# A change to a kernel

A Trainium2 kernel in raw Bass. Each change is traced through the code before it is run; then its result is given, and at the end why.

## The inputs

From the reference program:

~~~python
D_MODEL = 1024
BATCH = 1
SEQ = 512
DEPTH = 2
DEC_BATCH = 8
DEC_SEQ = 1
PAST_LEN = 4096
PAGE_SIZE = 128
N_EVEN = (DEPTH + 1) // 2
N_ODD = DEPTH // 2
D_PLE = 256
D_FF = 4 * D_MODEL
RMS_EPS = 1e-6
GN_EPS = 1e-5
CHUNK = 128
A_HEADS = 8
A_HD = 64
A_W = A_HEADS * A_HD
A_DECAY_LORA = 64
A_AAA_LORA = 64
A_GATE_LORA = 128
A_SHIFT_W = 3 * A_W + A_DECAY_LORA + A_AAA_LORA + A_GATE_LORA
A_SPLITS = [A_W, 2 * A_W, 3 * A_W, 3 * A_W + A_DECAY_LORA, 3 * A_W + A_DECAY_LORA + A_AAA_LORA]
A_LN_EPS = 64e-5
B_HEADS = 4
B_HD = 128
B_W = B_HEADS * B_HD
B_CONV = 4
B_IN_W = 4 * B_W + 2 * B_HEADS
B_SPLITS = [B_W, 2 * B_W, 3 * B_W, 4 * B_W, 4 * B_W + B_HEADS]
MIX0_IN = A_SHIFT_W + B_IN_W
MIX0_OUT = A_W + B_W
C_HEADS = 4
C_DK = 256
C_DV = 512
C_OUT_W = C_HEADS * C_DV
C_IN_W = 2 * C_HEADS * C_DK + 2 * C_OUT_W
ROPE_BASE = 10000.0
kernel_name = 'rwkv7_mlstm_retention_hybrid_step'
~~~

The reference program's inputs, by name, type and shape:

~~~text
x_prompt: float32 [1, 512, 1024]
x_sample: float32 [8, 1, 1024]
state_rwkv_shift: float32 [1, 8, 1792]
state_rwkv_S: float32 [1, 8, 8, 64, 64]
state_mlstm_conv: float32 [1, 8, 3, 1024]
state_mlstm_C: float32 [1, 8, 4, 128, 128]
state_mlstm_n: float32 [1, 8, 4, 128]
state_mlstm_m: float32 [1, 8, 4]
state_ret_S: float32 [1, 8, 4, 256, 512]
p_prompt: float32 [2, 1, 512, 256]
p_sample: float32 [2, 8, 1, 256]
norm_g: float32 [2, 4, 1024]
ffn_up: float32 [2, 1024, 4096]
ffn_down: float32 [2, 4096, 1024]
ple_gate: float32 [2, 1024, 1024]
ple_proj: float32 [2, 256, 1024]
mix0_w_in: float32 [1, 1024, 3848]
rw_mu: float32 [1, 1792]
rw_w0: float32 [1, 512]
rw_w2: float32 [1, 64, 512]
rw_a0: float32 [1, 512]
rw_a2: float32 [1, 64, 512]
rw_g2: float32 [1, 128, 512]
rw_kk: float32 [1, 512]
rw_ka: float32 [1, 512]
rw_rk: float32 [1, 8, 64]
rw_ln: float32 [1, 512]
ml_conv_w: float32 [1, 4, 1024]
ml_conv_b: float32 [1, 1024]
ml_i_bias: float32 [1, 4]
ml_f_bias: float32 [1, 4]
ml_gn: float32 [1, 512]
mix0_w_out: float32 [1, 1024, 1024]
ret_w_in: float32 [1, 1024, 6144]
ret_gn: float32 [1, 2048]
ret_w_out: float32 [1, 2048, 1024]
~~~

## The kernel

This version passes the check below. Parts that the changes do not touch are left out, as marked.

~~~python
from contextlib import ExitStack
from itertools import zip_longest
import numpy as np
import concourse.bass as bass
from concourse import mybir
F32 = mybir.dt.float32
F32R = mybir.dt.float32r
ALU = mybir.AluOpType
ACT = mybir.ActivationFunctionType
P = 128
D = 1024
KD = D // P
TP = 512
NS = 8
T = TP + NS
# ... lines 16 to 20 left out
L = 128
NG = TP // L
SUB = 64
AH, AHD = 8, 64
BH, BHD = 4, 128
CH, CDK, CDV = 4, 256, 512
NA = 14
NB = 16
NB1 = NB + 1
RMS_EPS = 1e-6
GN_EPS = 1e-5
A_LN_EPS = 64e-5
C0 = float(np.exp(-0.5))
# ... lines 34 to 36 left out
    at, out = 0, {}
# ... lines 38 to 40 left out
    return out, at
VEC, NVEC = columns([
    ("norm_g", 64), ("mu", NA), ("w0", 4), ("a0", 4), ("kk", 4), ("ka", 4), ("rk", 4), ("rln", 4),
    ("cw", 32), ("cb", 8), ("mgn", 4), ("rgn", 16), ("ib", 1), ("fb", 1), ("m", NS),
    ("shift", NA * NS), ("conv", 8 * 3 * NS), ("n", BH * NS), ("pad", KD * 36), ("w2a2", 512), ("g2", 512)])
# ... lines 46 to 52 stand in the diff
    def put(name, a):
        at, n = CON[name]
        c[:a.shape[0], at:at + n] = a.reshape(a.shape[0], n)
    i = np.arange(P)
    row, col = i[:, None], i[None, :]
    put("ident", np.eye(P, dtype=f))
    put("ones", np.ones((P, P), f))
    put("mean_d", np.full((P, P), 1.0 / D, f))
    same64 = row // 64 == col // 64
    put("ones64", same64.astype(f))
    put("mean64", same64.astype(f) / f(64))
    put("mean128", np.full((P, P), 1.0 / 128, f))
    put("mean512", np.full((P, P), 1.0 / 512, f))
    r64, c64 = row % SUB, i[None, :SUB]
    near16 = r64 // 16 == c64 // 16
    put("tri16", np.concatenate([near16 & (r64 < c64), near16 & (r64 > c64), r64 <= c64], 1).astype(f))
    put("tri", np.concatenate([r64 < c64, r64 <= c64], 1).astype(f))
    put("near", np.concatenate([(c64 // 16 % 2 == 1) & (r64 // 16 == c64 // 16 - 1),
                                (r64 // 32 % 2 == 1) & (c64 // 32 == r64 // 32 - 1)], 1).astype(f))
    put("ident64", (r64 == c64).astype(f))
    put("reset", np.broadcast_to((col % SUB != 0).astype(f), (P, P)))
    put("neg", np.where(row <= col, 0.0, NEG).astype(f))
# ... lines 75 to 77 left out
    put("sel", sel.reshape(4, -1))
    half = CDK // 2
    pos = np.concatenate([np.arange(TP), np.full(NS, 4096)]).astype(f)
    inv = (f(10000.0) ** (-np.arange(half, dtype=f) / f(half))).astype(f)
    ang = (pos[None, :] * inv[:, None]).astype(f)
    put("cos", np.cos(ang))
    put("sin", np.sin(ang))
    lg = np.log1p(-np.exp2(-5.0 - np.arange(CH)))
# ... lines 86 to 91 stand in the diff
def in_turn(*parts):
    for _ in zip_longest(*parts):
        pass
class Steps:
    def __init__(self, sem, names, base=0):
        self.sem, self.names, self.base, self.at_now = sem, names, base, 0
    def at(self, name, it=0):
        return self.sem, it * len(self.names) + (self.base + self.names.index(name) + 1)
    def step(self, name):
        want = self.names[self.at_now % len(self.names)]
        assert name == want, (name, want)
        self.at_now += 1
        return self.sem, 1
# ... lines 105 to 107 left out
    def take(self, *dims):
        n = int(np.prod(dims))
        for s in self.free:
            if s[2] + n <= s[1]:
                ap = s[0][:, s[2]:s[2] + n]
                s[2] += n
                if len(dims) == 1:
                    return ap
                names = "abcd"[:len(dims)]
                return ap.rearrange(f"p ({' '.join(names)}) -> p {' '.join(names)}",
                                    **{k: d for k, d in zip(names[1:], dims[1:])})
        raise AssertionError(f"no room for {dims}: {[(s[1], s[2]) for s in self.free]}")
# ... lines 120 to 149 left out
def program(nc, stop=None, **dram):
    with ExitStack() as ctx:
# ... lines 152 to 177 left out
        ps = ctx.enter_context(nc.psum_tensor("ps", [P, 8, 512], F32))
        def tiles(t, n=KD, w=T):
# ... lines 180 to 186 left out
        ub = big[:, NA * (T + 1):NA * (T + 1) + NB * T].rearrange("p (k t) -> p k t", t=T)
# ... lines 188 to 194 left out
        def C(name, i=0, n=None):
            a, w = CON[name]
            n = w if n is None else n
            return con[:, a + i:a + i + n]
# ... lines 199 to 238 left out
        def part(name, names_by_engine):
            return {k: Steps(sem(f"{name}_{k}"), v, int(k == "dve")) for k, v in names_by_engine.items()}
        def gemm(pe, name, nk, rhs, before=None):
# ... lines 242 to 299 left out
        def act_rms(act, r):
# ... lines 301 to 303 left out
            nc.scalar.activation(two(rt), ps[:, 4:6, 0:HALF], ACT.Sqrt, bias=RMS_EPS).then_inc(s_rt, 1)
        def dve_rinv(dve, r):
            dve.wait_ge(s_rt, r + 1)
            nc.vector.reciprocal(rb, rt).then_inc(s_rb, 1)
# ... lines 308 to 315 left out
        def act_outproj(act, name, n, out, ahead=None):
            for mt in range(KD):
# ... lines 318 to 323 left out
                nc.scalar.activation(two(out[:, mt, :]), bank(mt % 2), ACT.Copy).then_inc(s_bank, 1)
# ... lines 325 to 332 left out
        def dve_residual(dve, n, out, h, gain, split=None):
            def low(kt):
                lyr, g = split
                if g is None:
                    dve.wait_ge(s_gh, 8 * lyr + kt + 1)
                    nc.vector.tensor_tensor(hl[:, kt, :], h[:, kt, :], hh[:, 8 + kt, :].bitcast(F32),
                                            ALU.subtract).then_inc(s_gl, 1)
                    return
                dve.wait_ge(s_xg, 8 * (2 * lyr + 1) + kt + 1)
                nc.vector.scalar_tensor_tensor(xl[:, kt, :], h[:, kt, :], V("norm_g", g * 8 + kt),
                                               xh[:, kt, :].bitcast(F32), ALU.mult, ALU.subtract).then_inc(s_xl, 1)
# ... lines 344 to 362 left out
        r0 = Space(pieces)
        sho = r0.take(NA, NS + 1)
        cvo = r0.take(8, 11)
        ct = r0.take(NG * BH)
# ... lines 367 to 373 stand in the diff
        rwkv_space = Space([r[0][:, r[2]:] for r in r0.free] + [slot[0][:, :]])
        kkr = pjw[:, :].rearrange("p (j t) -> p j t", j=4)
        ytok = slot[1][:, 0:4 * TP].rearrange("p (g h j n) -> p g h j n", g=NG, h=2, j=2)
        bon_all = slot[1][:, 4 * TP:8 * TP].rearrange("p (j t) -> p j t", j=4)
        ksq = [sqr[1][:, 0:TP], free[:, 2 * T:2 * T + TP]]
        yln = [pjw[:, k * TP:k * TP + TP] for k in range(2)]
        class RwkvBuffers:
            def __init__(self, r, s_first):
# ... lines 382 to 389 left out
                rows = r.take(12 * SUB)
# ... lines 391 to 394 left out
                self.rows = rows.rearrange("p (a n) -> p a n", a=3)
# ... lines 396 to 407 left out
        keyed = Steps(sem("keys_normalised"), ["kkn", "kka"])
        ready_d = [Steps(sem(f"chunk_factors_half{h}"), ["at", "bt", "kt", "rt"]) for h in range(2)]
        ready_a = [Steps(sem(f"chunk_decays_half{h}"), ["p", "q"]) for h in range(2)]
        s_one, s_kk, s_kka, s_kkp = sem("ones_ready"), sem("keys_scaled"), sem("keys_squared"), sem("key_norms")
        def bk(b, n=4):
            return ps[:, b, 0:n * P].rearrange("p (h t) -> p h t", t=P)
        def bc(ap, n):
            return ap.unsqueeze(2).to_broadcast([ap.shape[0], ap.shape[1], n])
        def mid(ap, k):
            return ap.unsqueeze(1).to_broadcast([ap.shape[0], k, ap.shape[1]])
        rw = [{k: Steps(sem(f"rwkv_half{h}_{k}"), names) for k, names in
# ... lines 419 to 436 left out
        rn_c = [Steps(sem(f"rwkv_norm_half{h}"), ["sum", "yc", "sq", "var"]) for h in range(2)]
        ysq = ysq_t[:, :].rearrange("p (k n) -> p k n", n=SUB)
        def dve_chunk_norm(dve, h, g):
# ... lines 440 to 445 left out
            v.scalar_tensor_tensor(y, bc(nsum[:, k], SUB), -1.0 / SUB, y, ALU.mult, ALU.add).then_inc(*rn_c[h].step("yc"))
            yield
            dve.wait_ge(*rn_c[h].at("yc", g))
            if h:
                dve.wait_ge(*rn_c[0].at("var", g))
            elif g:
                dve.wait_ge(*rn_c[1].at("var", g - 1))
            v.tensor_tensor(ysq, y, y, ALU.mult).then_inc(*rn_c[h].step("sq"))
            dve.wait_ge(*rn_c[h].at("sq", g))
            v.tensor_reduce(nvar[:, k], ysq, mybir.AxisListType.X, ALU.add).then_inc(*rn_c[h].step("var"))
            yield
        def dve_rwkv(dve):
            v = nc.vector
            def half(h):
# ... lines 460 to 476 left out
                for g in range(NG):
                    def after(steps, name):
                        dve.wait_ge(*steps.at(name, g))
# ... lines 480 to 490 left out
                    v.tensor_tensor(b.t1, b.ddd[:, :, SUB:2 * SUB], mid(C("ident64"), 4), ALU.add).then_inc(*rd.step("t1"))
# ... lines 492 to 502 left out
                    v.tensor_tensor(b.e8t, heads(ps[:, Y, 0:256]), mid(C("ident64"), 4), ALU.add).then_inc(*rd.step("e8t"))
# ... lines 504 to 533 left out
                    for c in range(2):
# ... lines 535 to 545 left out
                        v.tensor_tensor(S[1 - c], b.xs, b.pp[g % 2][:, :, c, SUB - 1:SUB].to_broadcast([P, 2, SUB]),
                                        ALU.mult).then_inc(*rd.step(["mid", "end"][c]))
# ... lines 548 to 554 left out
            for ones in rows_of_ones:
                v.memset(ones, 1.0).then_inc(s_one, 1)
# ... lines 557 to 566 left out
        def act_rwkv(act):
            a = nc.scalar
            def half(h):
                rd, ra, rp, rl, b = rw[h]["dve"], rw[h]["act"], rw[h]["pe"], rw[h]["pool"], halves_of_heads[h]
                X, Y, W = rw_first(h), rw_first(h) + 2, rw_first(h) + 3
                for g in range(NG):
                    def after(steps, name):
                        act.wait_ge(*steps.at(name, g))
                    after(rd, "ddd")
                    a.activation(b.nn.rearrange("p (q j) n -> p q j n", q=2),
                                 ps[:, X:X + 2, 0:6 * SUB].rearrange("p q (j n) -> p q j n", j=2)[:, :, :, 0:2 * SUB],
                                 ACT.Copy).then_inc(*ra.step("raw"))
                    yield
                    after(rp, "d2")
                    a.activation(b.dq2[:, 0], ps[:, Y, 0:256], ACT.Copy).then_inc(*ra.step("d2"))
                    yield
                    after(rp, "d4")
                    a.activation(b.dq4[:, 0], ps[:, Y, 0:256], ACT.Copy).then_inc(*ra.step("d4"))
                    after(rp, "av")
                    a.activation(b.rows[:, 1:3], ps[:, X + 1, :].rearrange("p (a n) -> p a n", a=2),
                                 ACT.Copy).then_inc(*ra.step("av"))
# ... lines 588 to 593 left out
                    a.activation(b.btk, ps[:, X + 1, :].rearrange("p (a n) -> p a n", a=2),
                                 ACT.Copy).then_inc(*ra.step("bk"))
                    yield
                    after(rp, "t8")
                    a.activation(b.tp8[:, 0], ps[:, Y, 0:256], ACT.Copy).then_inc(*ra.step("t8"))
                    after(rp, "mv")
                    a.activation(b.rows[:, 0], ps[:, X, 0:256], ACT.Copy).then_inc(*ra.step("mv"))
# ... lines 601 to 624 left out
                    def after(steps, name):
                        pool.wait_ge(*steps.at(name, g))
# ... lines 627 to 658 left out
                    def after(steps, name, back=0):
                        pe.wait_ge(*steps.at(name, g - back))
# ... lines 661 to 816 left out
        eight = C("ident")[0:NS, 0:NS]
# ... lines 818 to 820 left out
            def after(steps, name, it=0):
                dve.wait_ge(*steps.at(name, it))
# ... lines 823 to 886 left out
            v.tensor_tensor(xyc, xyc, xr, ALU.mult).then_inc(*sd2.step("yn"))
# ... lines 888 to 894 left out
        def act_rwkv1(act):
            a = nc.scalar
            def after(steps, name, it=0):
                act.wait_ge(*steps.at(name, it))
# ... lines 899 to 907 left out
            a.activation(xy, ps[:, 4, 0:32].rearrange("p (j t) -> p j t", j=4), ACT.Copy).then_inc(*sa.step("y"))
            after(sd2, "yc")
            a.activation(xq, xyc, ACT.Square).then_inc(*sa.step("ysq"))
            after(sp2, "var")
            a.activation(xr, ps[:, 6, 0:32].rearrange("p (j t) -> p j t", j=4), ACT.Sqrt,
                         bias=A_LN_EPS).then_inc(*sa.step("ysd"))
        def pe_rwkv1(pe):
            def after(steps, name, it=0):
                pe.wait_ge(*steps.at(name, it))
            flat = lambda x: x.rearrange("p j t -> p (j t)")
            halves = [slice(64 * par, 64 * par + 64) for par in range(2)]
            for h in range(2):
                pe.wait_ge(*rw[h]["dve"].at("y", NG - 1))
            after(sa, "sq")
            pe.matmul(ps[:, 0, 0:32], C("ones64"), flat(xq), start=True, stop=True).then_inc(*sp_.step("norm"))
# ... lines 923 to 929 left out
            pe.matmul(ps[:, 0, 32:64], C("ones64"), flat(xbo), start=True, stop=True).then_inc(*sp_.step("bonus"))
# ... lines 931 to 952 left out
            pe.matmul(ps[:, 5, 0:32], C("mean64"), flat(xy), start=True, stop=True).then_inc(*sp2.step("mean"))
            after(sa, "ysq")
            pe.matmul(ps[:, 6, 0:32], C("mean64"), flat(xq), start=True, stop=True).then_inc(*sp2.step("var"))
# ... lines 956 to 970 left out
        tl_p, tl_d, tl_a = [Steps(sem(f"mlstm_norm_{k}"), n) for k, n in
# ... lines 972 to 978 left out
        def dve_mlstm(dve):
# ... lines 980 to 984 left out
            for g in range(NG + 1):
                def after(steps, name, back=0):
                    dve.wait_ge(*steps.at(name, g - back))
                front, norm = g < NG, g > 0
                if norm:
                    after(tl_p, "mean", 1)
                    v.tensor_tensor(HB, HB, bk(7), ALU.subtract).then_inc(*tl_d.step("yc"))
                yield
                if front:
# ... lines 994 to 1000 left out
                    v.tensor_tensor(IW, mk(0), bc(mprev, P), ALU.add).then_inc(*md.step("iwa"))
# ... lines 1002 to 1007 left out
                if norm:
                    after(tl_a, "ysd", 1)
                    v.reciprocal(rr, rr).then_inc(*tl_d.step("ri"))
                    after(tl_d, "ri", 1)
                    v.tensor_tensor(rr, rr, idn, ALU.mult).then_inc(*tl_d.step("r"))
                if front:
                    after(mp, "rows")
                    after(ma, "wc")
                    v.tensor_tensor(KH, mk(2), bc(wi, P), ALU.mult).then_inc(*md.step("kh"))
# ... lines 1017 to 1027 left out
                if front:
                    after(mp, "num")
                    v.tensor_tensor(HB, mk(0), ubg(12, g), ALU.mult).then_inc(*md.step("ho"))
                    after(ma, "abs")
                    dve.wait_ge(*row_a.at("en"))
                    v.tensor_tensor(idn, idn, en[:, ds(4 * g, 4)], ALU.max).then_inc(*md.step("dn"))
                    after(md, "dn")
                    v.reciprocal(idn, idn).then_inc(*md.step("id"))
# ... lines 1036 to 1042 left out
        def act_mlstm(act):
            a = nc.scalar
            act.wait_ge(s_cvd, 10)
            for g in range(NG + 1):
                def after(steps, name, back=0):
                    act.wait_ge(*steps.at(name, g - back))
                front, norm = g < NG, g > 0
                if front:
                    if g:
                        after(mp, "st", 1)
                    a.activation(kS, ubg(4, g), ACT.Copy, scale=BHD ** -0.5).then_inc(*ma.step("k"))
                if norm:
                    after(tl_d, "yc", 1)
                    a.activation(SQ, HB, ACT.Square).then_inc(*tl_a.step("ysq"))
                if front:
                    after(mp, "rows")
                    a.activation(vo[:, :, 0:P], mk(3), ACT.Copy).then_inc(*ma.step("vo"))
# ... lines 1060 to 1068 left out
                if norm:
                    after(tl_d, "v", 1)
                    a.activation(rr, rr, ACT.Sqrt, bias=GN_EPS).then_inc(*tl_a.step("ysd"))
                yield
                yield
                if front:
                    after(mp, "den")
                    a.activation(idn, den_ps, ACT.Abs).then_inc(*ma.step("abs"))
                yield
        def pe_mlstm(pe):
            sel = lambda h: C("sel", h * P, P)[0:4]
            pe.wait_ge(s_bank, NB + 2)
            for g in range(NG + 1):
                def after(steps, name, back=0):
                    pe.wait_ge(*steps.at(name, g - back))
# ... lines 1084 to 1090 left out
                if norm:
                    if g == 1:
                        pe.wait_ge(*row_a.at("en"))
                    pe.matmul(bk(7), C("mean128"), HB, start=True, stop=True).then_inc(*tl_p.step("mean"))
                if front:
# ... lines 1096 to 1098 left out
                    for h in range(4):
                        pe.transpose(mk(2)[:, h, :], kS[:, h, :], C("ident"))
                        mm = pe.transpose(mk(3)[:, h, :], ub[:, 8 + h, L * g:L * g + L], C("ident"))
                    mm.then_inc(*mp.step("rows"))
                    for h in range(4):
                        mm = pe.matmul(mk(1)[:, h, :], kS[:, h, :], ub[:, h, ds(L * g, L)], start=True, stop=True)
                    mm.then_inc(*mp.step("sc"))
                yield
                if norm:
                    after(tl_a, "ysq", 1)
                    for h in range(4):
                        mm = pe.matmul(var_ps[:, h:h + 1], SQ[:, h, :], C("mean128", 0, 1), start=True, stop=True)
                    mm.then_inc(*tl_p.step("var"))
                yield
                if norm:
                    after(tl_d, "r", 1)
                    for h in range(4):
                        mm = pe.matmul(bk(7)[:, h, :], rr[:, h:h + 1].to_broadcast([P, P]), C("ident"),
# ... lines 1117 to 1119 left out
                if front:
# ... lines 1121 to 1126 left out
                    mm.then_inc(*mp.step("num"))
                    for h in range(4):
                        pe.matmul(den_ps[:, h:h + 1], PT[:, h, :], C("ones", 0, 1), start=True, stop=False)
                        mm = pe.matmul(den_ps[:, h:h + 1], QI[:, h, :], cn[:, h, P:P + 1], start=False, stop=True)
                    mm.then_inc(*mp.step("den"))
                    for h in range(4):
                        mm = pe.matmul(state_ps(h), KH[:, h, :], vo[:, h, :], start=True, stop=True)
                    mm.then_inc(*mp.step("st"))
# ... lines 1135 to 1152 stand in the diff
            v = nc.vector
            def after(steps, name, it=0):
                dve.wait_ge(*steps.at(name, it))
            yield
            after(na, "bc")
            iw, wi1, en1 = [sb3[:, :, 8 * k:8 * k + 8] for k in range(3)]
            v.scalar_tensor_tensor(khs, ubs(4), BHD ** -0.5, wi1, ALU.mult, ALU.mult).then_inc(*nd.step("kh"))
            v.tensor_tensor(n_new, V("n", 0, 32).rearrange("p (h s) -> p h s", h=4), iw,
                            ALU.mult).then_inc(*nd.step("nw"))
            after(nd, "nw")
# ... lines 1163 to 1202 stand in the diff
            after(nd2, "rinv")
            v.tensor_tensor(hs, hs, ds1, ALU.mult).then_inc(*nd2.step("yn"))
            after(nd2, "yn")
            v.tensor_tensor(ubs(0), hs, bc(V("mgn", 0, 4), NS), ALU.mult).then_inc(*nd2.step("out"))
            yield
        def act_mlstm1(act):
            a = nc.scalar
            def after(steps, name, it=0):
                act.wait_ge(*steps.at(name, it))
            act.wait_ge(*row_d.at("en"))
            a.activation(sr[0:4], sr[0:4], ACT.Exp).then_inc(*na.step("exp"))
            after(np_, "bc")
# ... lines 1215 to 1222 stand in the diff
            a.activation(ua[:, 13, 1:], ua[:, 13, 1:], ACT.Sigmoid).then_inc(s_tn, 1)
            yield
            act.wait_ge(s_shf, 7)
            act.wait_ge(*tl_d.at("out", NG - 1))
            for j in range(4):
                if j >= 2:
                    act.wait_ge(s_kkp, j - 1)
                a.activation(ksq[j % 2], ua[:, 4 + j, 1:TP + 1], ACT.Square, scale=V("kk", j)).then_inc(s_kka, 1)
                if j % 2:
# ... lines 1232 to 1250 stand in the diff
            def after(steps, name, it=0):
                pe.wait_ge(*steps.at(name, it))
# ... lines 1253 to 1263 stand in the diff
                mm = pe.matmul(ps[:, 4, 24 * h:24 * h + 24], C("sel", h * P, P)[0:4], sr[0:4, :],
                               start=True, stop=True)
            mm.then_inc(*np_.step("bc"))
# ... lines 1267 to 1286 stand in the diff
                    square_sums(3)
                yield
# ... lines 1289 to 1309 stand in the diff
            for part_ in parts:
                yield from part_
        s_ev, s_sub, s_shf = sem("in_evacuated"), sem("shift_difference"), sem("shift_mixed")
        s_raw = sem("raw_saved")
# ... lines 1314 to 1318 left out
        RD = ["i", "ib", "f", "fb", "abs", "lf", "zero", "b", "c", "m", "nm", "nmt", "mo", "t", "tm", "iw", "wi",
              "en", "ct"]
        row_d, row_a, row_p = (Steps(sem(f"rows_{k}"), n) for k, n in
                               [("dve", RD), ("act", ["gate", "exp", "ln", "en"]), ("pe", ["ct"])])
        def dve_in0(dve):
# ... lines 1324 to 1327 left out
            with dve.Fori(0, 2) as i:
                for m in range(4):
                    t, s = 4 * i + m, m % 2
                    u = lambda a, b: ub[:, ds(t, 1), a:b].squeeze(1)
# ... lines 1332 to 1335 left out
                    w = lambda j: vec[:, ds(VEC["cw"][0] + 8 * j + t, 1)]
# ... lines 1337 to 1347 left out
            with dve.Fori(0, 2) as i:
                for m in range(4):
                    t = 4 * i + m
                    dve.wait_ge(s_tile, t + 8 + 1)
                    v.tensor_tensor(two(ub[:, ds(t + 8, 1), :].squeeze(1)), bank(m % 2), two(rb),
# ... lines 1353 to 1356 left out
        def dve_rows(dve):
            v = nc.vector
            def after(steps, name):
                dve.wait_ge(*steps.at(name))
            cr, nr, tr = crow[0:4], nmrow[0:4], nmtrow[0:4]
# ... lines 1362 to 1371 left out
            v.scalar_tensor_tensor(er, fr, -1.0, fr, ALU.mult, ALU.max).then_inc(*row_d.step("abs"))
            yield
            after(row_a, "ln")
            v.scalar_tensor_tensor(fr, fr, 0.0, er, ALU.min, ALU.subtract).then_inc(*row_d.step("lf"))
# ... lines 1376 to 1379 left out
            v.tensor_tensor(cr[:, 0:TP], ir[:, 0:TP], er[:, 0:TP], ALU.subtract).then_inc(*row_d.step("c"))
# ... lines 1381 to 1384 left out
            v.tensor_scalar(nr[:, 0:TP], tr[:, 0:TP], -1.0, None, ALU.mult).then_inc(*row_d.step("nm"))
            v.scalar_tensor_tensor(tr[:, 0:TP], er[:, 0:TP], -1.0, tr[:, 0:TP], ALU.mult,
                                   ALU.subtract).then_inc(*row_d.step("nmt"))
# ... lines 1388 to 1394 left out
            v.tensor_tensor(sr[0:4, 0:8], t_, m_, ALU.subtract).then_inc(*row_d.step("iw"))
            v.tensor_tensor(sr[0:4, 8:16], ir[:, TP:], m_, ALU.subtract).then_inc(*row_d.step("wi"))
# ... lines 1397 to 1403 left out
        def act_rows(act):
            a = nc.scalar
            act.wait_ge(*row_d.at("abs"))
            a.activation(er, er, ACT.Exp, scale=-1.0).then_inc(*row_a.step("exp"))
            act.wait_ge(*row_a.at("exp"))
            a.activation(er, er, ACT.Ln, bias=1.0).then_inc(*row_a.step("ln"))
# ... lines 1410 to 1437 left out
        def dve_tiles(dve):
# ... lines 1439 to 1442 left out
            def shift(m):
# ... lines 1444 to 1448 left out
                v.tensor_tensor(d[:, TP:], V("shift", NS * a_, NS), ua[:, a_, TP + 1:], ALU.subtract).then_inc(s_sub, 1)
# ... lines 1450 to 1467 left out
            v.tensor_scalar(omka, V("ka", 0, 4), -1.0, 1.0, ALU.mult, ALU.add).then_inc(s_one, 1)
# ... lines 1469 to 1486 left out
        def pool_in0(pool):
            with pool.Fori(0, 4) as i:
                for s in range(2):
                    t = 2 * i + s
                    pool.wait_ge(s_bank, t + 3)
                    nc.gpsimd.tensor_copy(cvo[:, ds(t, 1), :].squeeze(1),
                                          ub[:, ds(t, 1), TP - 3:].squeeze(1)).then_inc(s_raw, 1)
# ... lines 1494 to 1496 left out
        def act_in0(act):
            a = nc.scalar
            act.wait_ge(s_vec, 16)
            with act.Fori(0, 2) as i:
                for m in range(4):
# ... lines 1502 to 1505 left out
                    a.activation(ub[:, ds(t, 1), :].squeeze(1), acc[m % 2], ACT.Silu).then_inc(s_cvd, 1)
# ... lines 1507 to 1510 left out
            a.activation(ub[:, 12:16, :], ub[:, 12:16, :], ACT.Sigmoid).then_inc(*row_a.step("gate"))
        def act_tiles(act):
# ... lines 1513 to 1519 left out
            act.wait_ge(*nd2.at("rinv"))
            a.activation(sdummy, sdummy, ACT.Sigmoid)
            for j in range(4):
                act.wait_ge(s_lp, 2 * j + 1)
                a.activation(two(sig[:, j, :]), pair(j, 0), ACT.Sigmoid, bias=V("w0", j)).then_inc(s_lc, 1)
                act.wait_ge(s_lp, 2 * j + 2)
                a.activation(two(aa[:, j, :]), pair(j, 1), ACT.Sigmoid, bias=V("a0", j)).then_inc(s_lc, 1)
# ... lines 1527 to 1529 left out
                a.activation(factor[j][:, 0:TP], aa[:, j, 0:TP], ACT.Identity, scale=V("ka", j),
                             bias=omka[:, j:j + 1]).then_inc(s_tb, 1)
# ... lines 1532 to 1534 left out
            act.wait_ge(s_cum, 4 * NG)
            for h in range(2):
                act_decays(act, h, 0)
            for j in range(4):
                act.wait_ge(s_lp, 8 + j + 1)
                a.activation(two(gg[:, j, :]), ps[:, 4 + 2 * (j % 2):6 + 2 * (j % 2), 0:HALF],
                             ACT.Copy).then_inc(s_lc, 1)
        def pe_tiles(pe):
# ... lines 1543 to 1548 left out
            def all_tiles():
                hi, lo_ = part_of(xh), part_of(xl)
                for m in range(NA):
                    pe.wait_ge(s_bank, NB1 + m + (2 if m else 0))
                    pe.wait_ge(s_wl, NB1 + m + 1)
                    for kt in range(KD):
                        at = slice(kt * P, (kt + 1) * P)
# ... lines 1556 to 1561 left out
                            yield
            tiles_ = all_tiles()
            def last(r):
                for _ in range(plan[r] - (plan[r - 1] if r else 0)):
                    next(tiles_)
# ... lines 1567 to 1573 stand in the diff
            for j in range(4):
                if j == 1:
                    pe.wait_ge(*nd2.at("out"))
                if j >= 2:
                    pe.wait_ge(s_lc, 2 * j - 2)
                w = V("w2a2", j * P, P)
                for hf in range(2):
                    for n, r in enumerate([slice(0, 64), slice(64, P)]):
                        mm = pe.matmul(ps[:, 4 * (j % 2) + 2 * n + hf, 0:HALF], w[r], ua[r, 12, cols(hf)],
                                       start=True, stop=True)
# ... lines 1584 to 1596 stand in the diff
                for hf in range(2):
                    mm = pe.matmul(ps[:, 4 + 2 * (j % 2) + hf, 0:HALF], V("g2", j * P, P), ua[:, 13, cols(hf)],
                                   start=True, stop=True)
                mm.then_inc(s_lp, 1)
# ... lines 1601 to 1603 left out
        hole_c = con[:, CON["tri16"][0]:CON["rmask"][0]]
# ... lines 1605 to 1610 left out
        qz = r4_.take(8, NS, NS)
# ... lines 1612 to 1632 left out
        re = part("ret", dict(
            pe=["sc", "vr", "o", "st", "yt"],
            dve=["kt", "pt", "qd", "bn", "ag", "ri", "nm", "s"],
            act=["vt", "sd", "yn", "yo"]))
        ep, ed, ea = re["pe"], re["dve"], re["act"]
        e1 = {k: sem(f"ret1_{k}") for k in ("pe", "dve", "act")}
        ep1 = Steps(e1["pe"], ["yt"])
        ed1 = Steps(e1["dve"], ["bn", "ag", "ri", "nm", "y0", "y1", "y2", "y3", "x", "g", "low0", "low1"])
# ... lines 1641 to 1644 left out
        B_K, B_V, B_O, B_S, B_Y = 2, 3, 4, 5, 7
# ... lines 1646 to 1655 left out
        def dve_qkv(dve):
            v = nc.vector
            t0, base = GEMMS["qkv"][1], CHUNKS["qkv"]
            with dve.Fori(0, 4) as i:
                for pair in range(2):
# ... lines 1661 to 1672 left out
                    v.tensor_tensor(p1, x1, C("cos"), ALU.mult).then_inc(s_rope, 1)
                    v.tensor_tensor(p2, x2, C("sin"), ALU.mult).then_inc(s_rope, 1)
                    dve.wait_ge(s_rope, 16 * i + (n + 3))
                    v.tensor_tensor(y(0), p1, p2, ALU.subtract).then_inc(s_rope, 1)
                    dve.wait_ge(s_rope, 16 * i + (n + 4))
                    v.tensor_tensor(p1, x1, C("sin"), ALU.mult).then_inc(s_rope, 1)
                    v.tensor_tensor(p2, x2, C("cos"), ALU.mult).then_inc(s_rope, 1)
# ... lines 1680 to 1700 left out
        def dve_gate_low(dve, m):
            n = TP if m < 8 else T
            dve.wait_ge(s_yh, m + 1)
            nc.vector.tensor_tensor(hl[:, m, 0:n], hid[:, 16 + m, 0:n], hh[:, hh_at(m), 0:n].bitcast(F32),
                                    ALU.subtract).then_inc(s_yl, 1)
        def dve_ret(dve):
            v = nc.vector
            v.memset(ps[:, B_Y, :], 0.0)
            v.memset(qz, 0.0).then_inc(s_qz, 1)
            dve.wait_ge(s_qz, 1)
            for h in range(CH):
                for kk in range(2):
                    for b4 in range(2):
                        put = v.tensor_copy(qz[:, 2 * h + kk, 4 * b4:4 * b4 + 4, 2 * h + b4],
                                            hid[:, 2 * h + kk, TP + 4 * b4:TP + 4 * b4 + 4])
            put.then_inc(s_qz, 1)
            for s in range(STEPS):
                h, g, at = place(s)
                def after(steps, name, back=0):
                    dve.wait_ge(*steps.at(name, s - back))
# ... lines 1721 to 1731 left out
                v.tensor_scalar(kTk[s % 2], ps[:, B_K, 0:256], C("kdec", h, 1), None, ALU.mult).then_inc(*ed.step("kt"))
                v.tensor_tensor(PR[s % 2], ps[:, B_K, 256:384], C("rmask", h * P, P), ALU.mult).then_inc(*ed.step("pt"))
                v.tensor_tensor(QD[s % 2], hid[:, 2 * h:2 * h + 2, at], mid(C("qdec", h * P, P), 2),
                                ALU.mult).then_inc(*ed.step("qd"))
# ... lines 1736 to 1742 left out
                v.reciprocal(sdev[s % 2], sdev[s % 2]).then_inc(*ed.step("ri"))
# ... lines 1744 to 1773 left out
            v.reciprocal(sdS, sdS).then_inc(*ed1.step("ri"))
# ... lines 1775 to 1777 left out
            for m in range(4, 16):
                dve_gate_in(dve, m)
                dve_low(dve, c_q, 32 + m + 2)
                if m == 6:
                    dve.wait_ge(*ep1.at("yt"))
                    for e in range(4):
                        rows = ps[:, B_O, e * P:(e + 1) * P].rearrange("p (j n) -> p j n", j=4)[:, :, 0:8]
                        rows = rows.rearrange("p j (h c) -> p h c j", h=4)
                        y = hid[:, 16:32, TP:].rearrange("p (h e) (c j) -> p e h c j", e=4, c=2)[:, e]
                        for c in range(2):
                            put = v.tensor_copy(y[:, :, c], rows[:, :, c])
                        put.then_inc(*ed1.step(f"y{e}"))
                    dve.wait_ge(*ed1.at("y3"))
                    v.tensor_tensor(ysx, hid[:, 16:24, TP:], bc(V("rgn", 0, 8), NS), ALU.mult).then_inc(*ed1.step("x"))
                dve_gate_mult(dve, m)
                dve_gate_low(dve, m)
                if m == 8:
# ... lines 1795 to 1797 left out
                    for a in range(2):
                        v.tensor_tensor(by_half(hl[:, 0:8, TP:])[:, a], by_half(ysg)[:, a],
                                        hh_first(a).bitcast(F32), ALU.subtract).then_inc(*ed1.step(f"low{a}"))
# ... lines 1801 to 1803 left out
        def act_gate_high(act, m):
            n = TP if m < 8 else T
            act.wait_ge(s_yg, m + 1)
            nc.scalar.activation(hh[:, hh_at(m), 0:n], hid[:, 16 + m, 0:n], ACT.Copy).then_inc(s_yh, 1)
        def act_ret(act):
            a = nc.scalar
            act.wait_ge(s_rope, 65)
            a.activation(ks, hid[:, 8:16, TP:], ACT.Copy, scale=CDK ** -0.5).then_inc(s_ks, 1)
            def decay(s):
                act.wait_ge(s_rin[s % 2], 16 * (s // 2 + 1))
                r = ring[:, 4 * (s % 2):4 * (s % 2) + 4, :]
                a.activation(r, r, ACT.Copy, scale=CDEC_ONE[s // NG]).then_inc(s_dec, 1)
            for s in range(STEPS):
                h, g, at = place(s)
                def after(steps, name):
                    act.wait_ge(*steps.at(name, s))
# ... lines 1820 to 1845 left out
                a.activation(YN[s % 2], ps[:, B_O, :], ACT.Identity, scale=sdev[s % 2],
                             bias=nmu[s % 2]).then_inc(*ea.step("yn"))
# ... lines 1848 to 1890 left out
                def after(steps, name, back=0):
                    pe.wait_ge(*steps.at(name, s - back))
# ... lines 1893 to 1971 left out
        def pe_chunk(pe, base, c, i, par, x, lo, start, stop, waits=None):
# ... lines 1973 to 1992 left out
            def tile(m, i=0, waits=None):
                pe.wait_ge(s_bank, (t0 + m + 1) + 4 * i)
                pe_chunk(pe, CHUNKS[name], m, i, m % 2, hi, lo, True, True, waits).then_inc(s_tile, 1)
# ... lines 1996 to 2406 left out
def lay_out(i):
# ... lines 2408 to 2418 left out
    def put(name, a, rows=P):
        at, n = VEC[name]
        vec[:rows, at:at + n] = np.asarray(a).reshape(rows, n)
# ... lines 2422 to 2434 left out
    na, nb = NA * P, (NA + NB) * P
# ... lines 2436 to 2486 left out
~~~

## The check

Each version is built for the chip and then run in the instruction-level simulator with its race detector on. The run must end, and the outputs must be finite and agree with the reference within bounds. A version can fail by a data race, a semaphore race, a deadlock, NaN or inf, wrong values, a read of memory that it has not written, or a refusal by the build. The simulator fills memory that was never written with NaN and refuses most reads of bytes that still belong to an earlier tile.

## Change 1, to the kernel above

~~~diff
--- before.py
+++ after.py
@@ -46,7 +46,7 @@
 CON, NCON = columns([
     ("mean_d", P), ("ident", P), ("ones", P), ("ones64", P), ("mean64", P), ("mean128", P), ("mean512", P),
     ("tri16", 3 * SUB), ("tri", 2 * SUB), ("near", 2 * SUB), ("ident64", SUB), ("reset", P), ("neg", P), ("sel", 4 * P),
-    ("cos", T), ("sin", T), ("rmask", CH * P), ("qdec", CH * P), ("kdec", CH)])
+    ("cos", T), ("sin", T), ("rmask", CH * P), ("qdec", CH * P), ("kdec", CH), ("eights", NS)])
 def shape_constants():
     f = np.float32
     c = np.zeros((P, NCON), f)
@@ -86,6 +86,7 @@
     put("rmask", np.stack([np.where(row <= col, np.exp(np.maximum(col - row, 0) * g), 0.0) for g in lg], 1) * CDK ** -0.5)
     put("qdec", np.broadcast_to(np.stack([np.exp((i + 1) * g) for g in lg])[None], (P, CH, P)))
     put("kdec", np.stack([np.exp((L - 1 - i) * g) for g in lg], 1) * CDK ** -0.5)
+    put("eights", np.tile(np.eye(NS, dtype=f), (P // NS, 1)))
     return c
 CDEC_CHUNK = [float(np.exp(L * np.log1p(-np.exp2(-5.0 - h)))) for h in range(CH)]
 CDEC_ONE = [float(np.exp(np.log1p(-np.exp2(-5.0 - h)))) for h in range(CH)]
@@ -367,7 +368,7 @@
         sr = r0.take(24)
         mo = r0.take(NS + 1)
         s_end = [r0.take(2, SUB) for _ in range(2)]
-        omka, rn, rn32 = r0.take(4), r0.take(32), r0.take(P)
+        omka = r0.take(4)
         sdummy = r0.take(1)
         nsum, nvar = r0.take(32), r0.take(32)
         crow, nmrow, nmtrow = tmp[0], tmp[1], rt
@@ -1135,18 +1136,22 @@
                 yield
         r3 = Space([big_rest, pieces[4], r2.free[0][0][:, r2.free[0][2]:]])
         vm3 = r3.take(NS, P)
-        rows2 = r3.take(2, 4, P)
+        rows2, nrow = r3.take(2, P), r3.take(P)
+        q_diag = r3.take(4, NS * NS)
         n_new, khs, qn, hs, ds1, ys = [r3.take(4, NS) for _ in range(6)]
         sb3 = r3.take(4, 24)
         cst = hbuf[1][:, 0:4 * NS * P].rearrange("p (h s n) -> p h s n", h=4, s=NS)
         m1_sem = {k: sem(f"mlstm1_{k}") for k in ("pe", "dve", "act")}
-        nd = Steps(m1_sem["dve"], ["kh", "nw", "n", "qn"])
-        ndj = Steps(m1_sem["dve"], ["vm", "cw", "c"], 4)
-        nd2 = Steps(m1_sem["dve"], ["dn", "dr", "h", "ho", "yc", "rinv", "yn", "out"], 4 + 12)
-        na = Steps(m1_sem["act"], ["exp", "bc", "rows", "abs", "ysq", "ysd"])
+        nd = Steps(m1_sem["dve"], ["kh", "nw", "n", "qn", "z", "qz", "vm"])
+        ndj = Steps(m1_sem["dve"], ["cw", "c"], 7)
+        nd2 = Steps(m1_sem["dve"], ["dn", "dr", "h", "ho", "yc", "rinv", "yn", "out"], 7 + 8)
+        na = Steps(m1_sem["act"], ["exp", "bc", "rows", "abs", "nr", "ysq", "ysd"])
         np_ = Steps(m1_sem["pe"], ["bc", "rows", "qn"])
         npj = Steps(m1_sem["pe"], ["outer"], 3)
-        np2 = Steps(m1_sem["pe"], ["num", "mean", "var"], 3 + 4)
+        np2 = Steps(m1_sem["pe"], ["num", "nt", "mean", "var"], 3 + 4)
+        row_tile = lambda h: slice(32 * h, 32 * h + NS)
+        LIVE = 3 * 32 + NS
+        key_root = ksq[1]
         ubs = lambda arr: ub[:, arr:arr + 4, TP:]
         p32 = lambda b: ps[:, b, 0:32].rearrange("p (h s) -> p h s", h=4)
         def dve_mlstm1(dve):
@@ -1163,40 +1168,41 @@
             v.tensor_tensor(n_new, n_new, khs, ALU.add).then_inc(*nd.step("n"))
             after(nd, "n")
             v.tensor_tensor(qn, n_new, ubs(0), ALU.mult).then_inc(*nd.step("qn"))
+            v.memset(q_diag, 0.0).then_inc(*nd.step("z"))
+            after(nd, "z")
+            v.tensor_copy(q_diag[:, :, 0::NS + 1], ubs(0)).then_inc(*nd.step("qz"))
             yield
             after(na, "rows")
+            v.tensor_tensor(vm3[0:LIVE], mid(rows2[0:LIVE, 1, :], NS), bc(C("eights")[0:LIVE], P),
+                            ALU.mult).then_inc(*nd.step("vm"))
             dve.wait_ge(s_cst, 16)
             for h in range(4):
-                if h:
-                    after(npj, "outer", h - 1)
-                v.tensor_tensor(vm3[0:NS], mid(rows2[0:NS, 1, h, :], NS), bc(eight, P),
-                                ALU.mult).then_inc(*ndj.step("vm"))
                 v.tensor_tensor(cst[:, h], cst[:, h], bc(iw[:, h, :], P), ALU.mult).then_inc(*ndj.step("cw"))
-                if h == 3:
-                    dve.wait_ge(s_kka, 5)
-                    v.reciprocal(rn, rn).then_inc(s_kk, 1)
                 yield
                 if h == 2:
                     dve.wait_ge(s_kkp, 4)
-                    v.tensor_scalar(rn, ps[:, 2, 0:32], 1e-24, None, ALU.max).then_inc(s_kk, 1)
+                    v.tensor_scalar(key_root, ps[:, 2, :], 1e-24, None, ALU.max).then_inc(s_kk, 1)
                 after(ndj, "cw", h)
                 after(npj, "outer", h)
                 v.tensor_tensor(cst[:, h], cst[:, h],
-                                ps[:, 4:6, :].rearrange("p q (s n) -> p (q s) n", n=P),
+                                ps[:, 4 + 2 * (h % 2):6 + 2 * (h % 2), :].rearrange("p q (s n) -> p (q s) n", n=P),
                                 ALU.add).then_inc(*ndj.step("c"))
+                if h == 3:
+                    dve.wait_ge(s_kka, 5)
+                    v.reciprocal(key_root, key_root).then_inc(s_kk, 1)
                 yield
             after(na, "abs")
             v.tensor_tensor(ds1, ds1, en1, ALU.max).then_inc(*nd2.step("dn"))
             after(nd2, "dn")
             v.reciprocal(ds1, ds1).then_inc(*nd2.step("dr"))
             after(nd2, "dr")
-            after(np2, "num")
-            v.tensor_tensor(hs, p32(6), ds1, ALU.mult).then_inc(*nd2.step("h"))
+            after(np2, "nt")
+            v.tensor_tensor(hs, p32(7), ds1, ALU.mult).then_inc(*nd2.step("h"))
             after(nd2, "h")
             v.tensor_tensor(hs, hs, ubs(12), ALU.mult).then_inc(*nd2.step("ho"))
             yield
             after(np2, "mean")
-            v.tensor_tensor(hs, hs, p32(7), ALU.subtract).then_inc(*nd2.step("yc"))
+            v.tensor_tensor(hs, hs, p32(4), ALU.subtract).then_inc(*nd2.step("yc"))
             yield
             after(na, "ysd")
             v.reciprocal(ds1, ds1).then_inc(*nd2.step("rinv"))
@@ -1215,8 +1221,7 @@
             a.activation(sb3, ps[:, 4, 0:96].rearrange("p (h n) -> p h n", h=4), ACT.Copy).then_inc(*na.step("bc"))
             yield
             after(np_, "rows")
-            a.activation(rows2[0:NS].rearrange("p k h n -> p k (h n)"), ps[0:NS, 5:7, :],
-                         ACT.Copy).then_inc(*na.step("rows"))
+            a.activation(rows2[0:LIVE], ps[0:LIVE, 5:7, 0:P], ACT.Copy).then_inc(*na.step("rows"))
             yield
             act.wait_ge(s_shf, 3)
             a.activation(ua[0:64, 12, 1:], ua[0:64, 12, 1:], ACT.Tanh).then_inc(s_tn, 1)
@@ -1232,19 +1237,19 @@
                     yield
                     yield
             act.wait_ge(s_kk, 1)
-            a.activation(rn, rn, ACT.Sqrt).then_inc(s_kka, 1)
-            yield
-            yield
-            act.wait_ge(s_kkp, 5)
-            a.activation(rn32[0:32], ps[0:32, 3, 0:P], ACT.Copy).then_inc(s_kka, 1)
+            a.activation(key_root, key_root, ACT.Sqrt).then_inc(s_kka, 1)
+            yield
             yield
             after(np_, "qn")
-            a.activation(ds1, p32(7), ACT.Abs).then_inc(*na.step("abs"))
+            a.activation(ds1, p32(3), ACT.Abs).then_inc(*na.step("abs"))
+            yield
+            after(np2, "num")
+            a.activation(nrow[0:LIVE], ps[0:LIVE, 6, 0:P], ACT.Copy).then_inc(*na.step("nr"))
             yield
             after(nd2, "yc")
             a.activation(ys, hs, ACT.Square).then_inc(*na.step("ysq"))
             after(np2, "var")
-            a.activation(ds1, p32(4), ACT.Sqrt, bias=GN_EPS).then_inc(*na.step("ysd"))
+            a.activation(ds1, p32(5), ACT.Sqrt, bias=GN_EPS).then_inc(*na.step("ysd"))
             yield
             yield
         def pe_mlstm1(pe):
@@ -1253,11 +1258,8 @@
             flat = lambda x: x.rearrange("p j t -> p (j t)")
             def square_sums(j):
                 pe.wait_ge(s_kka, j + 1)
-                for g in range(NG):
-                    at = (NG * g + j) * 2
-                    mm = pe.matmul(ps[:, 2, at:at + 2], ksq[j % 2][:, L * g:L * g + L], C("ones64")[:, 0::SUB],
-                                   start=True, stop=True)
-                mm.then_inc(s_kkp, 1)
+                pe.matmul(ps[32 * j:32 * j + 32, 2, :], C("ones64", 48, 32), ksq[j % 2], start=True,
+                          stop=True).then_inc(s_kkp, 1)
             pe.wait_ge(*tl_d.at("out", NG - 1))
             after(na, "exp")
             for h in range(4):
@@ -1267,20 +1269,19 @@
             yield
             after(nd, "kh")
             for h in range(4):
-                pe.transpose(ps[0:NS, 5, h * P:(h + 1) * P], khs[:, h, :], C("ident"))
-                mm = pe.transpose(ps[0:NS, 6, h * P:(h + 1) * P], ubs(8)[:, h, :], C("ident"))
+                pe.matmul(ps[row_tile(h), 5, 0:P], khs[:, h, :], C("ident"), start=True, stop=True)
+                mm = pe.matmul(ps[row_tile(h), 6, 0:P], ubs(8)[:, h, :], C("ident"), start=True, stop=True)
             mm.then_inc(*np_.step("rows"))
             after(nd, "qn")
-            pe.matmul(ps[:, 7, 0:32], C("ones"), flat(qn), start=True, stop=True).then_inc(*np_.step("qn"))
-            yield
-            after(na, "rows")
+            pe.matmul(ps[:, 3, 0:32], C("ones"), flat(qn), start=True, stop=True).then_inc(*np_.step("qn"))
+            yield
+            after(nd, "vm")
             for h in range(4):
-                after(ndj, "vm", h)
-                if h:
-                    after(ndj, "c", h - 1)
+                if h >= 2:
+                    after(ndj, "c", h - 2)
                 for q in range(2):
-                    mm = pe.matmul(ps[:, 4 + q, :], rows2[0:NS, 0, h, :],
-                                   vm3[0:NS, 4 * q:4 * q + 4, :], start=True, stop=True)
+                    mm = pe.matmul(ps[:, 4 + 2 * (h % 2) + q, :], rows2[row_tile(h), 0, :],
+                                   vm3[row_tile(h), 4 * q:4 * q + 4, :], start=True, stop=True)
                 mm.then_inc(*npj.step("outer"))
                 if h == 2:
                     square_sums(2)
@@ -1289,21 +1290,24 @@
                 if h == 1:
                     square_sums(0)
                     square_sums(1)
-                if h == 3:
-                    pe.wait_ge(s_kk, 2)
-                    pe.transpose(ps[0:32, 3, 0:P], rn, C("ident")).then_inc(s_kkp, 1)
                 yield
-            after(ndj, "c", 3)
             for h in range(4):
-                for b in range(NS):
-                    mm = pe.matmul(ps[:, 6, NS * h + b:NS * h + b + 1], cst[:, h, b, :],
-                                   ub[:, h, TP + b:TP + b + 1], start=True, stop=True)
+                after(ndj, "c", h)
+            for b in range(NS):
+                for h in range(4):
+                    mm = pe.matmul(ps[row_tile(h), 6, 0:P], q_diag[:, h, NS * b:NS * b + NS], cst[:, h, b, :],
+                                   start=b == 0, stop=b == NS - 1)
             mm.then_inc(*np2.step("num"))
+            after(na, "nr")
+            for h in range(4):
+                mm = pe.matmul(ps[:, 7, NS * h:NS * h + NS], nrow[row_tile(h), :],
+                               C("ident", 32 * h, NS)[row_tile(h)], start=True, stop=True)
+            mm.then_inc(*np2.step("nt"))
             after(nd2, "ho")
-            pe.matmul(ps[:, 7, 0:32], C("mean128"), flat(hs), start=True, stop=True).then_inc(*np2.step("mean"))
+            pe.matmul(ps[:, 4, 0:32], C("mean128"), flat(hs), start=True, stop=True).then_inc(*np2.step("mean"))
             yield
             after(na, "ysq")
-            pe.matmul(ps[:, 4, 0:32], C("mean128"), flat(ys), start=True, stop=True).then_inc(*np2.step("var"))
+            pe.matmul(ps[:, 5, 0:32], C("mean128"), flat(ys), start=True, stop=True).then_inc(*np2.step("var"))
             yield
             yield
         def one_step(*parts):
@@ -1567,7 +1571,6 @@
             in_tile_rounds(one_step(pe_rows(pe), pe_mlstm(pe), pe_mlstm1(pe)), lambda m: None, last)
             assert next(tiles_, None) is None
             pe.wait_ge(s_tn, 2)
-            pe.wait_ge(s_kka, 6)
             pe.wait_ge(s_bank, NA + NB1 + 2)
             pe.wait_ge(s_rt, 1)
             cols = lambda hf: slice(1 + hf * HALF, 1 + hf * HALF + HALF)
@@ -1584,13 +1587,13 @@
                         if hf == 1:
                             mm.then_inc(s_lp, 1)
             pe.wait_ge(s_lc, 6)
+            pe.wait_ge(s_kk, 2)
             for i in range(4):
-                for g in range(NG):
-                    for par in range(2):
-                        n = (NG * g + i) * 2 + par
-                        mm = pe.matmul(ps[SUB * par:SUB * par + SUB, i, g * P:g * P + P],
-                                       C("ident")[0:32, n:n + 1].to_broadcast([32, SUB]), rn32[0:32, :],
-                                       start=True, stop=True)
+                r = slice(32 * i, 32 * i + 32)
+                for par in range(2):
+                    n = 32 * i + 16 * par
+                    mm = pe.matmul(ps[SUB * par:SUB * par + SUB, i, :], C("ident", n, 1)[r].to_broadcast([32, SUB]),
+                                   key_root[r], start=True, stop=True)
                 mm.then_inc(s_kn, 1)
             for j in range(4):
                 pe.wait_ge(s_lc, 8 if j < 2 else 8 + j - 1)
~~~

### Trace

1. Hunks in order.
- CON gains `("eights", NS)` at the end: 8 floats, 32 bytes per partition; `put("eights", ...)` tiles an 8x8 identity down 128 rows.
- `rn`, `rn32` leave r0 (160 floats).
- r3: `rows2` becomes (2, P); `nrow` and `q_diag` (4, 64) are new. The step lists of m1_sem change. `row_tile`, LIVE = 104 and `key_root = ksq[1]` are new.
- DVE: memset and copy of `q_diag`, one `vm` for all heads, `key_root` maximum and reciprocal, outer banks alternating 4-5 / 6-7, reads moved to banks 7 and 4.
- ACT: rows copy of 104 partitions, sqrt of `key_root`, abs from bank 3, new `nr`, ysd from bank 5.
- PE: square sums in quadrant j of bank 2, rows as matmuls, qn in bank 3, row-tiled outer products, `num` accumulated over b, `nt`, mean in bank 4, var in bank 5.
- pe_tiles: `s_kka, 6` goes, `s_kk, 2` comes, and the broadcast is read from `key_root`.

2. Semaphore counts.
- DVE: kh 1, nw 2, n 3, qn 4, z 5, qz 6, vm 7. `ndj` base 7 gives cw 8, 10, 12, 14 and c 9, 11, 13, 15. `nd2` base 15 gives dn 16. This matches `7 + 8`, and program order agrees.
- ACT: exp 1, bc 2, rows 3, abs 4, nr 5, ysq 6, ysd 7, issued in that order.
- PE: bc, rows, qn are 1 to 3, outer 4 to 7, num 8, nt 9, mean 10, var 11, matching base 3 + 4.
- s_kk reaches 2, s_kka 5, s_kkp 4. The printed waits on s_kka 6 and s_kkp 5 are gone. Unseen lines could hold others; nothing printed does.

3. Does the key chain deadlock? ACT squares j=0,1, and PE sums 0,1 come after outer 1. Squares 2,3 wait for s_kkp 1 and 2. PE at h=2 issues outer 2 after `ndj c 0`, then sums 2 and 3. DVE at h=2 waits for s_kkp 4, writes `key_root`, then waits for outer 2. ACT sqrt waits for s_kk 1. PE outer 3 waits for c 1, already done. DVE after c 3 waits for s_kka 5 and takes the reciprocal. There is no cycle among these.

4. `key_root` is ksq[1], the source of sums 1 and 3. The overwrite follows `dve.wait_ge(s_kkp, 4)`, so both reads have ended. Between the reciprocal and the `s_kn` matmuls the bytes free[2T:2T+TP] must stay untouched; earlier they were dead once s_kkp reached 4. The definition and other users of `free` are left out, so a clobber is neither shown nor excluded.

5. Square sums by value. `C("ones64", 48, 32)` takes columns 48 to 79: 16 of the first head and 16 of the second. Output rows 32j to 32j+15 hold head 0, the next 16 head 1. In pe_tiles, n = 32i + 16par, and the ident column restricted to rows 32i..32i+31 selects exactly row n. For i=3, par=1, n=112, inside 96..127. The time columns are unchanged. Row tile 96 with K=32 is legal; the TensorE page of the Trainium skill lists starts 0/32/64/96. Row tile i writes only bank i, so row tiles do not share a bank here.

6. Rows. `khs[:, h, :]` is [128, 8] against ident, giving 8 rows at 32h. ACT copies 104 partitions, including rows 8..31 of the first three quadrants that these matmuls do not write. Are those bytes written? Banks 5 and 6, columns 0:128, carry whatever earlier work left. Bank 5 was written by the rms sums (`ps[:, 4:6, 0:HALF]`). Bank 6's earlier use lies in omitted lines. The gap rows pass into rows2 and vm3 but no matmul reads them: all use `row_tile(h)`. A never-written bank 6 would hurt, and no line shows that.

7. vm: eights row 32h+s is the unit vector s since 32 is a multiple of 8. vm3[32h+s, s', :] is value row s where s = s'. Outer: lhsT [8,128], rhs [8,4,128], output 512 columns, one bank. h=0 writes 4,5; h=1 writes 6,7; h=2 waits for c 0; h=3 for c 1. Banks 5,6 were read by ACT before vm, bank 4 by ACT bc before kh. DVE adds banks 4+2(h%2) through +1. These agree. Whether `eights` has landed by then depends on the constant load, which is left out.

8. q_diag: `0::9` of 64 gives 0, 9, ..., 63, eight places, matching ubs(0) [128,4,8]. Memset and copy are separated by a wait on z. Slice 8b..8b+7 has q at offset b only. Matmul b adds q_b times C_b into row b and zeros elsewhere. For b=0, start clears bank 6 in quadrant h; b=1..7 accumulate; groups are in different quadrants. The PSUM page states the clear covers bank × written quadrants, so interleaving over h does not wipe a neighbour. PE waited for c 0..3, so bank 6 is free and cst final.

9. nr copies 104 rows of bank 6; outer 1 and 3 wrote all 128 rows, so the gaps are written. nt: lhsT nrow[32h..+8], rhs an 8x8 identity from ident at column 32h, output columns 8h..8h+7 of bank 7; bank 7's last reader was c 3. The values equal the former layout [p, h, s].

10. A suspicion on nt: four row tiles (0, 32, 64, 96) write one bank and all quadrants with nothing between them. The PSUM page says two TensorE writes from different row tiles of one tiling mode to one bank × quadrant collide, with an error at four or more fp32 columns; here there are eight. On silicon this is a hazard. The TensorE page also says MATMULs start and complete in program order, and all four sit on one queue writing disjoint columns. Whether the simulator's detector models row-tile concurrency is not shown. This stays open as the strongest possible fault.

11. Banks handed on: qn now fills bank 3, read by ACT abs. pe_tiles j=0 writes bank 3 without waiting for nd2 out, but PE already waited for nr (5), behind abs (4). Bank 2's maximum is covered by s_kk 1 → sqrt → abs → nr → PE. Mean in bank 4 follows c 2; var in bank 5 likewise; ysd reads 5. Banks 4-7 at j=1 wait for nd2 out. All ordered.

12. ACT gains a wait for `num` before ysq. PE's num needs only c 0..3, and DVE's reciprocal needs the earlier sqrt. No printed ACT line after nr is needed by them. The interleaved tile evacuation is left out.

13. r3 takes shrink from 1024 to 256 + 128 + 256 floats, r0 by 160; CON grows by 32 bytes. No space fault appears.

14. Weighing: arithmetic, counts and bank hand-over close. Open are the row tiles in nt (a possible bank conflict), the life of `free`, and bank 6's gap rows. The riskiest new access is the reuse of ksq[1], whose first overwrite is closed by `dve.wait_ge(s_kkp, 4)`. The forecast is a pass, with a bank conflict as the main alternative.

Verdict before the run: it passes the check (chance of passing: 64 in 100).

### Result

The version failed with a data race.

~~~text
PsumBankConflict: PSUM bank conflict (core 0): PE WRITE(ps) and the earlier PE WRITE(ps) both use PSUM bank 7, partitions 0-31, and nothing orders them: the earlier instruction is PE instruction #1750 and engine PE is only synchronized with PE instructions through #1749. PSUM collision: two Tensor Engine matmuls from different row tiles (stationary operands at SBUF partitions 0 and 32, tiling mode 32x128) write the same PSUM bank quadrant (partitions 0-127 and 0-127) without ordering. The PE array runs different row tiles of one tiling mode concurrently; on trn2 this is NRT error 1004 (PSUM_COLLISION) at 4 or more fp32 columns per matmul and silently wrong sums at 1-2 columns.
Prior Instruction I-2052 :  PE Matmult wait:S[mlstm1_act]>=5 out=[dt.float32@ps_set+3584:[[4096, 128], [1, 8]]] in=[dt.float32@con_set+128:[[4252, 8], [1, 8]], dt.float32@free_set+3376:[[4160, 8], [1, 128]]] start_tensor_calc=True stop_tensor_calc=True tile_size=(32, 128) tile_position=(0, 0) 
Current Instruction I-2053 :  PE Matmult out=[dt.float32@ps_set+3592:[[4096, 128], [1, 8]]] in=[dt.float32@con_set+136224:[[4252, 8], [1, 8]], dt.float32@free_set+136496:[[4160, 8], [1, 128]]] start_tensor_calc=True stop_tensor_calc=True tile_size=(32, 128) tile_position=(32, 0) 
~~~

## Trying a fix

Step 10 found it: I-2052 and I-2053 are the `nt` matmuls of h=0 and h=1, row tiles 0 and 32, both writing bank 7. One K=104 matmul removes the row tiles. Outer products 0/2 and 1/3 share banks too, but waits on `c` order them.

~~~diff
--- before.py
+++ after.py
@@ -1300,8 +1300,6 @@
             mm.then_inc(*np2.step("num"))
             after(na, "nr")
-            for h in range(4):
-                mm = pe.matmul(ps[:, 7, NS * h:NS * h + NS], nrow[row_tile(h), :],
-                               C("ident", 32 * h, NS)[row_tile(h)], start=True, stop=True)
-            mm.then_inc(*np2.step("nt"))
+            picks = C("ident")[0:LIVE].rearrange("p (h n) -> p h n", h=4)[:, :, 0:NS]
+            pe.matmul(ps[:, 7, 0:32], nrow[0:LIVE, :], picks, start=True, stop=True).then_inc(*np2.step("nt"))
             after(nd2, "ho")
             pe.matmul(ps[:, 4, 0:32], C("mean128"), flat(hs), start=True, stop=True).then_inc(*np2.step("mean"))
~~~

One instruction writes all 32 columns of bank 7, still counting one `nt`. Identity columns 32h to 32h+7 select the live rows and multiply gap rows by zero; those rows of `nrow` hold finite outer products of h=3, written before `num`. No buffer or semaphore count changes. The main remaining risk is a later fault that this one hid, above all the longer life of `key_root` in `free`, whose other users are left out. Chance of passing: 76 in 100.

The patched version passed the check.

The run confirms that one K=104 matmul in place of four row-tiled ones cures the conflict; the patched version was not run on a chip. Nothing is added to the order. The repair gives up row tiling in `nt` alone, and now contracts over the gap rows too, so it needs them finite, as the full-height outer products of h=3 leave them. No other printed place needs mending.

## Why change 1 failed

By the PSUM page of the Trainium skill, writes from different row tiles of one tiling mode into one bank and quadrant collide, with error 1004 at four or more fp32 columns. Each `nt` matmul wrote eight, so by that page a chip would raise the error too (not run). Before the change there was no `nt`: `num` used the full-height operand `cst[:, h, b, :]`, so it had no row tiles to collide.

The trace in hindsight. Step 10 met the fault and did not follow it through. It quoted the rule and counted eight columns, then set against them that "MATMULs start and complete in program order" and asked whether the detector models concurrent row tiles.

Order of start and completion does not keep the tiles apart: the TensorE page also has them overlap, starting about 4 ns apart. Disjoint columns do not help either, since the collision is by bank and quadrant. The printed loop was enough to settle it: one wait before four matmuls, no wait between them, one bank.

Step 14 ranked this certain conflict below a pass and named the reuse of `ksq[1]` as the riskiest access. Step 14's other doubts, the life of `free` and the gap rows of bank 6 in the `rows` copy, concern lines that the patch leaves alone, and the patched version passed.

To carry over. When a change splits matmuls into row tiles by starting the stationary operand at different partitions, such as 0, 32, 64 and 96, list the bank and quadrants each one writes. Two different row tiles of one tiling mode that write the same bank and quadrant need a wait for the earlier one to finish or an explicit drain between them, or separate banks or quadrants, even with disjoint columns on one queue; or one taller matmul can replace them.
